# A change to a kernel

A Trainium2 kernel in raw Bass. Each change is traced through the code before it is run; then its result is given, and at the end why.

## The inputs

From the reference program:

~~~python
D_MODEL = 2048
BATCH = 1
SEQ = 256
DEPTH = 1
DEC_BATCH = 8
DEC_SEQ = 4
PAST_LEN = 256
PAGE_SIZE = 128
HEAD_DIM = 128
N_HEADS_TOTAL = D_MODEL // HEAD_DIM
N_HEADS_B = N_HEADS_TOTAL // 2
N_GROUPS_A = N_HEADS_TOTAL - N_HEADS_B
W_B = N_HEADS_B * HEAD_DIM
W_A = N_GROUPS_A * HEAD_DIM
D_MIX = W_A + W_B
CHUNK = 128
MOBA_BLOCK = 256
MOBA_TOPK = 3
MOBA_GATHER_ROWS = 64
NUM_BUCKETS = 32
MAX_DISTANCE = 1024
CONV_W = 3
D_FF = ((8 * D_MODEL // 3 + 127) // 128) * 128
ALPHA = (2 * DEPTH) ** 0.25
BETA = (8 * DEPTH) ** -0.25
LN_EPS = 1e-5
NEG_INF = -1e30
kernel_name = 'hymba_gmlp_moba_convffn_decoder_step'
_drawn_inputs = setup_inputs
def setup_inputs(seed: int = 0) -> dict:
    key = jax.random.key(seed)
    ks = jax.random.split(key, 32)
    f32 = jnp.float32
    n_pages = PAST_LEN // PAGE_SIZE
    n_used = DEC_BATCH * n_pages
    n_phys = n_used + max(1, n_used // 4)
    def nrm(k, shape, s):
        return jax.random.normal(k, shape, f32) * s
    page_table = jax.random.permutation(ks[0], n_phys)[:n_used].reshape(DEC_BATCH, n_pages).astype(jnp.int32)
    return {
        'x_prompt': nrm(ks[1], (BATCH, SEQ, D_MODEL), 1.0),
        'x_sample': nrm(ks[2], (DEC_BATCH, DEC_SEQ, D_MODEL), 1.0),
        'cache_k': nrm(ks[3], (DEPTH, n_phys, PAGE_SIZE, N_HEADS_B, HEAD_DIM), 1.0),
        'cache_v': nrm(ks[4], (DEPTH, n_phys, PAGE_SIZE, N_HEADS_B, HEAD_DIM), 1.0),
        'state_ffn_conv': nrm(ks[5], (DEPTH, DEC_BATCH, CONV_W - 1, 2 * D_FF), 1.0),
        'page_table': page_table,
        'c_prompt': nrm(ks[6], (BATCH, D_MODEL), 1.0),
        'c_sample': nrm(ks[7], (DEC_BATCH, D_MODEL), 1.0),
        'w_ada': nrm(ks[8], (DEPTH, D_MODEL, 6 * D_MODEL), 0.5 * D_MODEL ** -0.5),
        'b_ada': nrm(ks[9], (DEPTH, 6 * D_MODEL), 0.02),
        'w_in': nrm(ks[10], (DEPTH, D_MODEL, 3 * W_B + 2 * W_A), D_MODEL ** -0.5),
        'ln_sgu_g': 1.0 + nrm(ks[11], (DEPTH, W_A), 0.1),
        'ln_sgu_b': nrm(ks[12], (DEPTH, W_A), 0.02),
        'w_s': nrm(ks[13], (DEPTH, N_GROUPS_A, CHUNK, CHUNK), CHUNK ** -0.5),
        'b_s': 1.0 + nrm(ks[14], (DEPTH, N_GROUPS_A, CHUNK), 0.1),
        'rel_bias': nrm(ks[15], (NUM_BUCKETS, N_HEADS_B), 0.5),
        'norm_a_g': 1.0 + nrm(ks[16], (DEPTH, W_A), 0.1),
        'norm_b_g': 1.0 + nrm(ks[17], (DEPTH, W_B), 0.1),
        'w_out': nrm(ks[18], (DEPTH, D_MIX, D_MODEL), BETA * D_MIX ** -0.5),
        'ln1_g': 1.0 + nrm(ks[19], (DEPTH, D_MODEL), 0.1),
        'ln1_b': nrm(ks[20], (DEPTH, D_MODEL), 0.02),
        'w_up': nrm(ks[21], (DEPTH, D_MODEL, 2 * D_FF), D_MODEL ** -0.5),
        'w_conv': nrm(ks[22], (DEPTH, CONV_W, 2 * D_FF), CONV_W ** -0.5),
        'b_conv': nrm(ks[23], (DEPTH, 2 * D_FF), 0.02),
        'w_down': nrm(ks[24], (DEPTH, D_FF, D_MODEL), BETA * D_FF ** -0.5),
        'ln2_g': 1.0 + nrm(ks[25], (DEPTH, D_MODEL), 0.1),
        'ln2_b': nrm(ks[26], (DEPTH, D_MODEL), 0.02),
    }
def setup_inputs(seed=0):
    import zlib
    import numpy as np
    out = dict(_drawn_inputs(seed))
    spreads = {}
    factors = {'ln_sgu_b': 2.905,
     'b_s': 6.115,
     'norm_a_g': 5.522,
     'norm_b_g': 5.584,
     'ln1_b': 2.878,
     'b_conv': 8.0,
     'ln2_b': 2.907}
    for name, (base, spread) in spreads.items():
        noise = np.random.default_rng([zlib.crc32(name.encode()), seed]).standard_normal(out[name].shape)
        drawn = base * np.exp(spread * noise) if base else spread * noise
        out[name] = __import__('jax').numpy.asarray(drawn.astype(out[name].dtype))
    for name, factor in factors.items():
        out[name] = (out[name] * factor).astype(out[name].dtype)
    return out
~~~

## The kernel

This version passes the check below. Parts that the changes do not touch are left out, as marked.

~~~python
import math
from contextlib import ExitStack
import concourse.bass as bass
import numpy as np
from concourse import mybir
F32 = mybir.dt.float32
F32R = mybir.dt.float32r
I32 = mybir.dt.int32
ALU = mybir.AluOpType
ACT = mybir.ActivationFunctionType
AX = mybir.AxisListType
P = 128
D = 2048
SEQ = 256
NSEQ, TOK = 8, 4
SAMP = NSEQ * TOK
ROWS = SEQ + SAMP
HEADS = 8
# ... lines 19 to 21 left out
KT = D // P
FT = FF // P
BUCKETS, MAXDIST = 32, 1024
# ... lines 25 to 29 left out
CW = UW - 2
# ... lines 31 to 34 left out
SLAB = 2 * 4 * P
RING = 4
AHEAD = 3
# ... lines 38 to 53 left out
IN_SLABS = in_slabs()
# ... lines 55 to 101 left out
V_ADA, V_G1, V_B1, V_NA, V_NB, V_G2, V_B2, V_CONV = 0, 96, 112, 128, 136, 144, 160, 176
V_SG = V_CONV + 4 * 2 * FT
V_SB = V_SG + HEADS
V_ALL = V_SB + HEADS
# ... lines 106 to 109 left out
def buckets(n):
    nf = np.maximum(n, 1).astype(np.float32)
    half = BUCKETS // 2
# ... lines 113 to 131 left out
class Steps:
    def __init__(self, eng, sem):
        self.eng, self.sem, self.n, self.it, self.per, self.start = eng, sem, 0, None, 0, 0
    def link(self, ins):
        self.n += 1
        ins.then_inc(self.sem, 1)
        self.eng.wait_ge(self.sem, self.n if self.it is None else self.it * self.per + self.n)
# ... lines 139 to 144 left out
def decoder_layer_program(nc, io, n_phys):
    with ExitStack() as ctx:
        base = (nc.sbuf_base + 31) // 32 * 32
        ctx.enter_context(nc.sbuf_tensor("arena", [P, SBUF_BYTES // 4], F32))
        top = 0
        def place(name, shape, dt=F32, over=None):
            nonlocal top
            size = (4 * int(np.prod(shape[1:])) + 31) // 32 * 32
            offset = top if over is None else over
            if over is None:
                top += size
            assert offset + size <= SBUF_BYTES - 32, (name, offset + size)
            return nc.alloc_sbuf_tensor_at(name, shape, dt, offset=base + offset), offset
        T = KT * ROWS
        xT, _ = place("xT", [P, T])
        hH, o_h = place("hH", [P, T], F32R)
        hL, o_hl = place("hL", [P, T], F32R)
        modT, _ = place("modT", [P, 96 * MODS])
        vec, _ = place("vec", [P, V_ALL])
        cst, _ = place("cst", [P, C_ALL])
        ones, _ = place("ones", [P, P])
        cT, _ = place("cT", [P, KT * 32])
        raw, _ = place("raw", [P, RING * SLAB])
        wH, _ = place("wH", [P, RING * SLAB], F32R)
        wL, _ = place("wL", [P, RING * SLAB], F32R)
        ada, _ = place("ada", [P, RING * 1024])
        adaS, _ = place("adaS", [P, 512])
# ... lines 172 to 174 left out
        small, _ = place("small", [P, 160])
        cw, _ = place("cw", [P, 16])
        pages, _ = place("pages", [1, 16], I32)
        S4, o_s4 = place("S4", [P, 4 * ROWS])
# ... lines 179 to 184 left out
        mix, _ = place("mix", [P, 32 * ROWS], F32R, over=o_proj)
        adaX, _ = place("adaX", [P, 2 * 1024], over=o_h + 4 * H_SLOTS * ROWS)
        adaY, _ = place("adaY", [P, 2 * 1024], over=o_hl + 4 * H_SLOTS * ROWS)
        H32, _ = place("H32", [P, 4 * ROWS], over=o_v)
        hot, _ = place("hot", [BUCKETS + 1, REL_N], over=o_vn)
        rbias, _ = place("rbias", [BUCKETS + 1, HEADS], over=o_vn + 1568)
        bvec, _ = place("bvec", [HEADS, 2 * REL_N], over=o_vn + 1632)
        RRb, _ = place("RRb", [P, ROWS], over=o_vas)
        RRa, _ = place("RRa", [P, SEQ], over=o_hl + 17408)
        RRd, _ = place("RRd", [P, SAMP], over=o_h + 4384)
        VA0, _ = place("VA0", [P, 1024], over=o_h)
        VA1, _ = place("VA1", [P, 1024], over=o_hl)
        Lp, _ = place("Lp", [P, 2 * 384], over=o_va)
        Pp, _ = place("Pp", [P, 2 * 384], over=o_va + 3072)
        PTp, _ = place("PTp", [P, 2 * 384], over=o_va + 6144)
        BS, _ = place("BS", [P, 1024], over=o_vn)
        SG, _ = place("SG", [SAMP, 1024], over=o_s4)
        SH, _ = place("SH", [SAMP, 1024], over=o_past)
        SBi, _ = place("SBi", [P, 2 * ROWS], over=o_h)
        E4, _ = place("E4", [P, 2 * TOK], over=o_h + 2304)
        Qm, _ = place("Qm", [P, 2 * 256], over=o_h + 2336)
        Ls, _ = place("Ls", [P, 2 * ROWS], over=o_h + 4608)
        PTs, _ = place("PTs", [P, 4 * P], over=o_h + 6912)
        TB, _ = place("TB", [P, HEADS * 256], over=o_h + 9216)
        PN, _ = place("PN", [SAMP, 2 * P], over=o_h + 17408)
        KV0, _ = place("KV0", [P, 2048], over=o_hl + 9216)
        KV1, _ = place("KV1", [P, 2048], over=o_hl)
        KV2, _ = place("KV2", [P, 2048], over=o_h + 9216)
        PTm, _ = place("PTm", [P, 2 * 512], over=o_ws)
        OS, _ = place("OS", [P, 2 * P], over=o_bd)
        top = region
        ffH, o_ffH = place("ffH", [P, 16 * ROWS], F32R)
        ffL, o_ffL = place("ffL", [P, 16 * ROWS], F32R)
        U, _ = place("U", [P, 4 * UW])
        CV, o_cv = place("CV", [P, 4 * CW])
# ... lines 220 to 227 stand in the diff
        ps = ctx.enter_context(nc.psum_tensor("ps", [P, 8, 512], F32))
        bias_rows = nc.dram_tensor("bias_rows", [2 * HEADS, REL_N], F32, kind="Internal").ap()
        ident = cst[:, C_ID:C_ID + P]
        KV3, _ = place("KV3", [P, 2048], over=o_v)
        c_rows, _ = place("c_rows", [P, KT * MODS], over=o_v + 4 * 4 * ROWS)
        KV = (KV0, KV1, KV2, KV3)
        def sem(name):
            return ctx.enter_context(nc.semaphore(name))
        raw_in = [sem(f"raw_in{i}") for i in range(RING)]
        ada_in = [sem(f"ada_in{i}") for i in range(ADA_RING)]
        hi_done = sem("hi_done")
        split_done = sem("split_done")
        used = sem("used")
        tile_done = sem("tile_done")
        ada_used = sem("ada_used")
        bank_full = [sem(f"bank_full{i}") for i in range(8)]
        bank_free = [sem(f"bank_free{i}") for i in range(8)]
        dve_step = sem("dve_step")
        small_in, rest_in, bias_in, gate_in, past_in = sem("small_in"), sem("rest_in"), sem("bias_in"), sem("gate_in"), sem("past_in")
        x_in, x_rest_in, c_in = [sem("x_in0"), sem("x_in1"), sem("x_in2")], sem("x_rest_in"), sem("c_in")
        c_zeroed, c_silu, ones_set = sem("c_zeroed"), sem("c_silu"), sem("ones_set")
        adaS_ready = sem("adaS_ready")
        h32_early, h32_first, h32_one, hH_first, h_first = sem("h32_early"), sem("h32_first"), sem("h32_one"), sem("hH_first"), sem("h_first")
        hi_first, lo_first = sem("hi_first"), sem("lo_first")
        h32_ready, hH_ready, h_ready = sem("h32_ready"), sem("hH_ready"), sem("h_ready")
        gelu_ready, ws_ready = sem("gelu_ready"), sem("ws_ready")
        bvec_stored = sem("bvec_stored")
        sgu_in, table_in = sem("sgu_in"), sem("table_in")
        var_ready, va_sd, va_rs, va_ready, gm_ready = sem("var_ready"), sem("va_sd"), sem("va_rs"), sem("va_ready"), sem("gm_ready")
        vas_done = sem("vas_done")
        logit_ready, exp_ready, prob_ready = sem("logit_ready"), sem("exp_ready"), sem("prob_ready")
        kv_in, kv_used = [sem("kv_in0"), sem("kv_in1"), sem("kv_in2"), sem("kv_in3")], sem("kv_used")
        qm_ready, ptm_ready, pages_in, tails_stored = sem("qm_ready"), sem("ptm_ready"), sem("pages_in"), sem("tails_stored")
        s_logit, s_exp, s_prob = sem("s_logit"), sem("s_exp"), sem("s_prob")
        sq_part, sq_ready, m_ready, mH_ready, m_split = (
# ... lines 263 to 269 stand in the diff
            sem("conv_ready"), sem("silu_ready"), sem("ff32_ready"), sem("ffH_ready"), sem("ff_ready"))
        k_stored, v_stored, va_stored, stored = sem("k_stored"), sem("v_stored"), sem("va_stored"), sem("stored")
        taken, done = [1] * 5 + [0] * 3, [0] * 8
        JOBS = {}
        def take(pe, job, bank, it=0, per=0):
            if taken[bank]:
                pe.wait_ge(bank_free[bank], taken[bank] + it * per)
            JOBS[job] = (bank, done[bank], taken[bank], per)
            taken[bank] += 1
            return ps[:, bank, :]
        def fill(ins, job):
            done[JOBS[job][0]] += 1
            ins.then_inc(bank_full[JOBS[job][0]], 1)
        def filled(eng, job, it=0):
            bank, n, _, per = JOBS[job]
            eng.wait_ge(bank_full[bank], n + 1 + it * per)
            return ps[:, bank, :]
        def release(ins, job):
            ins.then_inc(bank_free[JOBS[job][0]], 1)
        def released(eng, job, it=0):
            bank, _, n, per = JOBS[job]
            eng.wait_ge(bank_free[bank], n + 1 + it * per)
        def tile(t, k, lo=0, hi=ROWS):
            return t[:, k * ROWS + lo:k * ROWS + hi]
        def tiles(t, k, n, lo=0, hi=ROWS):
            if isinstance(k, int):
                v = t[:, k * ROWS:(k + n) * ROWS]
            else:
                v = t[:, bass.ds(k * ROWS, n * ROWS)]
            return v.rearrange("p (k c) -> p k c", k=n)[:, :, lo:hi]
        def spread(ap, *dims):
            return bass.AP(ap.tensor, ap.offset, [list(ap.ap[0])] + [list(d) for d in dims])
# ... lines 302 to 334 left out
        def _(pe):
# ... lines 336 to 477 left out
            for i, (c, k, nk, p0, n, start, stop) in enumerate(IN_SLABS):
# ... lines 479 to 484 left out
                banks = [in_bank(c, p0 + t) for t in range(n)]
# ... lines 486 to 491 left out
                    fill(nc.tensor.matmul(b[0:HEADS, 0:REL_N], rbias[:, :], hot[:, :], start=True, stop=True), "bias")
# ... lines 493 to 533 left out
                fill(nc.tensor.matmul(b[:, P:3 * P], q(P, 2 * P), k(0, 2 * P), start=True, stop=True), ("S", h))
            def past_scores(n):
                pe.wait_ge(kv_in[n % 2], 32 * (n // 2 + 1))
                pe.wait_ge(qm_ready, n + 1)
                for h in range(HEADS):
                    hh, hq = divmod(h, 4)
                    keys = KV[n % 2][:, :].rearrange("p (g h c) -> p g h c", g=PAGES, h=HEADS)[:, :, h, :]
                    mm = nc.tensor.matmul(ps[32 * hq:32 * hq + 32, 6 + hh, 0:PAST], Qm[:, (n % 2) * 256 + h * 32:(n % 2) * 256 + (h + 1) * 32],
                                          keys, start=(n == 0), stop=(n == NSEQ - 1))
                mm.then_inc(kv_used, 1)
# ... lines 544 to 586 left out
            take(pe, "S past 1", 7)
            past_scores(0)
            turn_v(0, 1, 3)
            turn_v(1, 1, 4)
            turn_v(2, 1, 5)
# ... lines 592 to 599 stand in the diff
                if h == HEADS - 1:
                    past_scores(h)
                turn_probabilities(h - 1)
# ... lines 603 to 649 left out
                if t == 1 and kk == 2:
                    sum_squares("sum s", 4, 4, [RRb[:, SEQ:ROWS]], SEQ, ROWS)
            out_slab(15, between=sample_sum)
# ... lines 653 to 658 stand in the diff
                    for t in ((0, 1, 2, 3), (0, 1), (2, 3))[max(g - 2, 0)]:
                        mm = nc.tensor.transpose(b[0:n, t * P:(t + 1) * P], tile(S4, t, r * P, r * P + n), ident)
                    fill(mm, ("rows", ln, g, r))
            def spread_rows(ln):
                pe.wait_ge(ln_root, ln + 1)
                for j in range(2):
                    if j == 1:
                        pe.wait_ge(mean_ready, ln + 1)
                    b = take(pe, ("ln", ln, j), SPREAD_BANKS[ln][j])
                    for r in range(3):
                        n, at = P if r < 2 else SAMP, 142 + 3 * j + r
                        mm = nc.tensor.matmul(b[:, r * P:r * P + n], spread(small[0:n, at:at + 1], [0, P]), ident[0:n, 0:n], start=True, stop=True)
                    fill(mm, ("ln", ln, j))
# ... lines 672 to 686 stand in the diff
                    if g < 3:
                        if g == 0 and j == 0:
                            pe.wait_ge(m_split, 17)
# ... lines 690 to 715 left out
            def up_group(s, i0, job, it, per, halves=2, units=None, behind=None, turn=None):
                banks, deep = ([0, 1, 2, 3], 2) if halves == 2 else ([0, 2], 4)
# ... lines 718 to 735 left out
            for ph in range(3):
# ... lines 737 to 758 left out
                else:
                    for g in range(4):
                        for j in range(6):
# ... lines 762 to 767 left out
                            else:
                                part, k = 2 * (j // 3), 4 * (j % 3)
                                products(S_DN[2] + 18 + j, 18 + j, lambda kk: tile(ffH, k + kk), lambda kk: tile(ffL, k + kk), (part, part + 1),
                                         j % 3 == 0, j % 3 == 2, ktiles=4 if j % 3 < 2 else 3,
                                         taking=lambda t: take(pe, ("down", 2, 3, part + t), part + t))
                            if g and j == (2 if g < 3 else 0):
# ... lines 774 to 785 stand in the diff
                if not isinstance(s, int) or s >= RING:
                    sp.wait_ge(split_done, s - RING + 1)
                src = source[bass.ds(index, 1), :, :].rearrange("a p c -> (a p) c") if not isinstance(index, int) else source[index, :, :]
                sp.dma_start(raw[:, slot * SLAB:slot * SLAB + cols], src).then_inc(raw_in[slot], 16)
            def load_ada(a, slot):
                up = not isinstance(a, int)
                if up or a >= ADA_RING:
                    sp.wait_ge(ada_used, a - ADA_RING + 1)
                src = io["w_ada"][bass.ds(a, 1), :, :].rearrange("a p c -> (a p) c") if up else io["w_ada"][a, :, :]
                sp.dma_start(ada_slot(slot, up), src).then_inc(ada_in[slot], 16)
            def load_x(k, n):
                sp.dma_start(xT[:, k * ROWS:(k + n) * ROWS], io["xT"][:, k * ROWS:(k + n) * ROWS]).then_inc(x_in[k], 16)
# ... lines 798 to 850 left out
            for g in range(3):
                for j in range(6):
# ... lines 853 to 855 left out
                    else:
                        load(s, io["w_down_tail"], g, s % RING, SLAB // 2)
            for part in range(2):
                for j in range(2):
                    s = S_DN[2] + 18 + 3 * part + j
# ... lines 861 to 872 stand in the diff
            def eps_col(i):
                return small[:, 140 + i:141 + i]
            def hi(s, n4, slot, cols=SLAB):
                act.wait_ge(raw_in[slot], n4 * 16 + 16)
                if not isinstance(s, int) or s >= RING:
                    act.wait_ge(used, s - RING + 1)
                o = slot * SLAB
                nc.scalar.activation(wH[:, o:o + cols], raw[:, o:o + cols], ACT.Copy).then_inc(hi_done, 1)
# ... lines 881 to 883 left out
            def ada_copy(upto, bank=6, turn=None, cols=256):
# ... lines 885 to 887 left out
                nc.scalar.activation(adaS[:, 0:cols], ps[:, bank, 0:cols], ACT.Copy).then_inc(adaS_ready, 1)
# ... lines 889 to 891 left out
            def h_hi(p):
                act.wait_ge(h32_ready, p)
                nc.scalar.activation(tiles(hH, 2 * p % H_SLOTS, 2), tiles(H32, p % 2 * 2, 2), ACT.Copy).then_inc(hH_ready, 1)
# ... lines 895 to 904 left out
            def scale_va(r):
                n = P if r < 2 else SAMP
                nc.scalar.activation(va_rows(r), va_rows(r), ACT.Identity, scale=small[0:n, 42 + r:43 + r],
                                     bias=small[0:n, 45 + r:46 + r]).then_inc(va_ready, 1)
# ... lines 909 to 977 left out
            def attention():
# ... lines 979 to 1007 left out
                for hh in range(2):
                    e = nc.scalar.activation(Ls[:, hh * ROWS:(hh + 1) * ROWS], Ls[:, hh * ROWS:(hh + 1) * ROWS], ACT.Exp,
                                             bias=small[:, 58 + hh:59 + hh], accum_out=small[:, 60 + hh:61 + hh])
# ... lines 1011 to 1030 left out
                rows = b[:, 0:256].rearrange("p (h c) -> p h c", h=8)
# ... lines 1032 to 1038 left out
            def h_hi_one(k, samples, signal):
# ... lines 1040 to 1044 left out
                nc.scalar.activation(tile(hH, k, SEQ, ROWS), tile(H32, k, SEQ, ROWS), ACT.Copy).then_inc(signal, 1)
# ... lines 1046 to 1052 left out
            nc.scalar.activation(wH[:, 0:SLAB // 2], raw[:, 0:SLAB // 2], ACT.Copy).then_inc(hi_first, 1)
            h_hi_one(0, h32_first, hH_first)
            nc.scalar.activation(wH[:, SLAB // 2:SLAB], raw[:, SLAB // 2:SLAB], ACT.Copy).then_inc(hi_done, 1)
            def in_copy(i, t):
                c, p0 = IN_SLABS[i][0], IN_SLABS[i][3]
                in_filled(act, i, t)
                release(nc.scalar.activation(tile(proj, in_tile(c, p0 + t)), ps[:, in_bank(c, p0 + t), 0:ROWS], ACT.Copy), ("in", c, p0 + t))
# ... lines 1060 to 1062 left out
            for t in range(3, 8):
                in_copy(0, t)
            in_hi(2)
            for t in range(3, 8):
# ... lines 1067 to 1077 stand in the diff
                    in_hi(i + AHEAD)
                if i in TURN_AT:
                    unit_copy(TURN_AT[i])
                if i < 10 and IN_SLABS[i][2] == 2:
# ... lines 1082 to 1085 left out
                if i == 9:
                    act.dma_start(xT[:, 4 * ROWS:], io["xT"][:, 4 * ROWS:]).then_inc(x_rest_in, 16)
# ... lines 1088 to 1100 left out
                            copy_sum(g - 1, 0)
                        if g == 3 and j == 3:
                            copy_sum(3, 0)
# ... lines 1104 to 1112 stand in the diff
                    t = 2 * (g - 3)
                    y = nc.scalar.activation(tiles(xT, 12 + t, 2), tiles(S4, t, 2), ACT.Copy)
                y.then_inc(s4_copied, 1)
            out_rest()
            def deviation(ln):
                act.wait_ge(ln_var, ln + 1)
                nc.scalar.activation(small[:, 130:133], spread(small[:, 135:136], [2, 3]), ACT.Sqrt, bias=eps_col(1)).then_inc(ln_sd, 1)
            copy_sum(4, 0)
            deviation(0)
            def h2_of(k):
                s, o = (SC2 + k) * MODS, (SH2 + k) * MODS
                return nc.scalar.activation(tile(H2, k % 4, 0, SEQ), tile(xT, k, 0, SEQ), ACT.Identity,
                                            scale=modT[:, s:s + 1], bias=modT[:, o:o + 1])
            for k in range(2):
                act.wait_ge(xn_ready, k + 1)
# ... lines 1128 to 1130 left out
                nc.scalar.activation(tile(hH, k), tile(H2, k), ACT.Copy).then_inc(h2H, 1)
            for c in range(1, 8):
                act.wait_ge(xn_ready, c + 2)
# ... lines 1134 to 1145 left out
            def affine(c):
                for k in (2 * c, 2 * c + 1):
                    y = nc.scalar.activation(tile(xT, k), tile(xT, k), ACT.Identity, scale=vec[:, V_G1 + k:V_G1 + k + 1],
                                             bias=vec[:, V_B1 + k:V_B1 + k + 1])
                y.then_inc(x1_ready, 1)
            def up_rows(G, job, it, s_last, td, halves=2):
                banks = [0, 1, 2, 3] if halves == 2 else [0, 2]
# ... lines 1153 to 1170 left out
            for ph in range(3):
                s0, td, G0 = S_UP[ph], TD_UP[ph], GROUPS_BEFORE[ph]
                if ph == 0:
                    for u in range(2):
                        for i in range(1, 17):
                            half = i // 8 - 1
# ... lines 1177 to 1205 left out
                if ph < 2:
                    with act.Fori(0, 4) as g:
                        for i in range(1, 9):
# ... lines 1209 to 1214 stand in the diff
                            if 0 < q < 24 - AHEAD:
                                s = S_DN[2] + q + AHEAD
# ... lines 1217 to 1242 stand in the diff
            vec_tt, vec_ts, vec_stt = nc.vector.tensor_tensor, nc.vector.tensor_scalar, nc.vector.scalar_tensor_tensor
            def lo(s, slot, cols=SLAB):
                dve.wait_ge(hi_done, s + 1)
                o = slot * SLAB
                vec_tt(wL[:, o:o + cols], raw[:, o:o + cols], wH[:, o:o + cols].bitcast(F32), ALU.subtract).then_inc(split_done, 1)
# ... lines 1248 to 1268 left out
            def modulate(p):
# ... lines 1270 to 1273 left out
                scale, shift = mods(16 + k, 2)[1], mods(k, 2)[1]
# ... lines 1275 to 1293 left out
            def in_copy(i, t):
                c, p0 = IN_SLABS[i][0], IN_SLABS[i][3]
                in_filled(dve, i, t)
                release(nc.vector.tensor_copy(tile(proj, in_tile(c, p0 + t)), ps[:, in_bank(c, p0 + t), 0:ROWS]), ("in", c, p0 + t))
# ... lines 1298 to 1416 left out
            for i in range(2):
                for t in range(3):
# ... lines 1419 to 1432 stand in the diff
                    lo(i + 2, (i + 2) % RING)
                elif i < IN_N:
                    _, _, _, _, n, _, stop = IN_SLABS[i]
# ... lines 1436 to 1446 left out
                if i in TURN_AT:
                    q = TURN_AT[i]
                    _, n, first, second = MOD_UNITS[q]
                    mod_finish(("turn", q), (first, second), gate=q in GATE_UNITS, n=2 if n == HALF else 4)
                    if q == 3:
# ... lines 1452 to 1459 stand in the diff
                    release(nc.vector.tensor_copy(bvec[:, REL_N:2 * REL_N], b[0:HEADS, 0:REL_N]), "bias")
                sgu_step(i)
# ... lines 1462 to 1471 left out
            def fold_norm(half):
                k = 8 * half
                shift, scale, temp = mods_from(SH2 + k), mods_from(SC2 + k), mods_from(k)
# ... lines 1475 to 1616 left out
            rows = proj[:, 8 * ROWS:16 * ROWS].rearrange("p (k c) -> p c k", k=8)[:, SEQ:ROWS, :]
# ... lines 1618 to 1626 left out
            vec_tt(tiles(mix, 0, 8, SEQ, ROWS), m, tiles(mix, 8, 8, SEQ, ROWS).bitcast(F32), ALU.subtract).then_inc(m_split, 1)
            out_step(16)
            def residual(g, ln, job, gate_tile, td, s_last, at=0, n=4):
                if ln or g:
                    dve.wait_ge(s4_copied, 5 * ln + g)
# ... lines 1632 to 1640 left out
                vec_tt(x, x, tiles(xT, 4 * g + at, n, SEQ, ROWS), ALU.add).then_inc(s4_ready, 1)
            def row_statistics(g, ln):
                lo_col, hi_col = ((0, 512), (0, 256), (256, 512))[max(g - 2, 0)]
                for r in range(3):
# ... lines 1645 to 1659 stand in the diff
                ins.then_inc(ln_var, 1)
                dve.wait_ge(ln_sd, ln + 1)
# ... lines 1662 to 1668 stand in the diff
                steps.link(vec_tt(x, x, spread(b[:, 0:1], [0, 2], [1, ROWS]), ALU.mult))
            def centred(c):
                scaled(0, c)
                shifted(c)
            def shifted(c):
                b = filled(dve, ("ln", 0, 1))
                x = tiles(xT, 2 * c, 2)
                vec_tt(x, x, spread(b[:, 0:1], [0, 2], [1, ROWS]), ALU.add).then_inc(xn_ready, 1)
# ... lines 1677 to 1753 left out
            def gated(G, gg, halves):
# ... lines 1755 to 1757 left out
                rows = lambda x: spread(x[:, :, SEQ + 2:SEQ + 3], [CW, halves], [TOK + 2, NSEQ], [1, TOK])
# ... lines 1759 to 1782 left out
            for ph in range(3):
# ... lines 1784 to 1828 left out
                else:
                    for g in range(4):
                        for j in range(6):
# ... lines 1832 to 1837 left out
                            if 0 < q < 24 - AHEAD:
                                lo(s, s % RING, slab_columns(s))
                            if 0 < g < 3 and j == 3:
                                row_statistics(g - 1, 1)
# ... lines 1842 to 1855 stand in the diff
            pool.sem_inc(tails_ready, 1)
            pool.dma_start(cst[:, 0:P], io["cst"][:, 0:P]).then_inc(small_in, 16)
            pool.dma_start(vec[:, 0:V_G1], io["vec"][:, 0:V_G1]).then_inc(small_in, 16)
# ... lines 1859 to 1863 left out
            pool.dma_start(vec[:, V_G1:], io["vec"][:, V_G1:]).then_inc(rest_in, 16)
# ... lines 1865 to 1869 left out
            def load_rows(at, name, n):
                pool.dma_start(at[:, :], bass.AP(io[name].tensor, 0, [[0, n], [1, 1024]])).then_inc(sgu_in, 16)
# ... lines 1872 to 1892 left out
            rows = bias_rows.tensor
# ... lines 1894 to 1951 left out
                with pool.Fori(0, UP_GROUPS[ph]) as g:
                    group(g + GROUPS_BEFORE[ph], ("up", ph), g)
# ... lines 1954 to 1959 stand in the diff
            pool.wait_ge(va_stored, 16)
def kernel(**inputs):
# ... lines 1962 to 1993 left out
        _, n, first, second = unit
# ... lines 1995 to 1998 left out
        return np.concatenate([w_ada[tile_of(j), cols(t, 4)] for t in (first, second)], 1)
# ... lines 2000 to 2004 left out
    vec = np.concatenate([col(a["b_ada"]), col(a["ln1_g"]), col(a["ln1_b"]), col(a["norm_a_g"]), col(a["norm_b_g"]),
# ... lines 2006 to 2028 left out
    io = {k: nc.dram_tensor(k, v.shape, mybir.dt.from_np(v.dtype), kind="ExternalInput").ap() for k, v in arrays.items()}
    io.update({k: nc.dram_tensor(k, s, F32, kind="ExternalOutput").ap() for k, s in outs.items()})
    decoder_layer_program(nc, io, n_phys)
    r = run_bass_kernel_spmd(nc, [arrays], core_ids=[0]).results[0]
# ... lines 2033 to 2039 stand in the diff
    conv_s = f(tails[:, :, 2:].reshape(P, 2 * FT, NSEQ, 2).transpose(2, 3, 1, 0)).reshape(1, NSEQ, 2, 2 * FF)
    half = HEADS * P
    return (y_p.reshape(1, SEQ, D), y_s.reshape(NSEQ, TOK, D),
            f(kv_p[:, :half]).reshape(1, 1, SEQ, HEADS, P), f(kv_p[:, half:]).reshape(1, 1, SEQ, HEADS, P), conv_p,
            f(kv_s[:, :half]).reshape(1, NSEQ, TOK, HEADS, P), f(kv_s[:, half:]).reshape(1, NSEQ, TOK, HEADS, P),
            np.asarray(r["va"]).reshape(1, NSEQ, TOK, 1024), conv_s)
~~~

## The check

Each version is built for the chip and then run in the instruction-level simulator with its race detector on. The run must end, and the outputs must be finite and agree with the reference within bounds. A version can fail by a data race, a semaphore race, a deadlock, NaN or inf, wrong values, a read of memory that it has not written, or a refusal by the build. The simulator fills memory that was never written with NaN and refuses most reads of bytes that still belong to an earlier tile. The race detector takes semaphore waits and drains, with what follows from them, as order. Queue order serves between TensorE's matmuls and transposes, except in the row-tile case below; on another engine it does not order a compute instruction's write after an earlier compute instruction's read, whatever the distance. It also counts as data races, when nothing orders them, two engines on one PSUM bank and 32-partition quadrant, reads included; two matmuls from different row tiles of one tiling mode into one bank and quadrant; and two Pool instructions in which different Q7 cores both read or both write the same 16 partitions, the cores being counted from each operand's start partition. A wait on an engine's compute instruction covers its earlier compute instructions. Most reads of SBUF or PSUM bytes last written under another tensor's name are refused, padding included.

## Change 1, to the kernel above

~~~diff
--- before.py
+++ after.py
@@ -220,8 +220,10 @@
         SA, o_sa = place("SA", [P, 2 * CW])
         Ff, _ = place("Ff", [P, 2 * ROWS])
         E, _ = place("E", [P, 2 * FT * 18])
-        WN, _ = place("WN", [P, 12 * ROWS], over=o_h)
-        last_rows = [place(f"LR{r}", [n, 512], over=o_hl + 2048 * r)[0] for r, n in enumerate((P, P, SAMP))]
+        Y, _ = place("Y", [P, KT * SEQ], over=o_h)
+        sample_norm, _ = place("SN", [P, 2 * SAMP], over=o_h + 4 * KT * SEQ)
+        RW = [[place(f"RW{g}{r}", [P, 512], over=o_hl + 2048 * (2 * g + r))[0] for r in range(2)] for g in range(4)]
+        YS, _ = place("YS", [P, KT * SAMP], over=o_hl + 2048 * 8)
         H2, _ = place("H2", [P, 4 * ROWS], over=o_sa)
         adaF, _ = place("adaF", [P, 2 * 1024], over=o_ffH + 4 * 8 * ROWS)
         adaG, _ = place("adaG", [P, 2 * 1024], over=o_ffL + 4 * 8 * ROWS)
@@ -263,7 +265,9 @@
             sem("sq_part"), sem("sq_ready"), sem("m_ready"), sem("mH_ready"), sem("m_split"))
         s4_ready, s4_copied = sem("s4_ready"), sem("s4_copied")
         ln_var, ln_sd, ln_root, mean_ready = sem("ln_var"), sem("ln_sd"), sem("ln_root"), sem("mean_ready")
-        xn_ready, x1_ready, w_ready, y_ready, y_last = sem("xn_ready"), sem("x1_ready"), sem("w_ready"), sem("y_ready"), sem("y_last")
+        xn_ready, x1_ready, ya_ready, yd_ready = sem("xn_ready"), sem("x1_ready"), sem("ya_ready"), sem("yd_ready")
+        rows_kept, rows_a, rows_d, xs_ready, ys_step, ys_stored = (
+            sem("rows_kept"), sem("rows_a"), sem("rows_d"), sem("xs_ready"), sem("ys_step"), sem("ys_stored"))
         h2_prompt, h2_32, h2H, h2_ready = sem("h2_prompt"), sem("h2_32"), sem("h2H"), sem("h2_ready")
         pads_set, past_ready, tails_ready = sem("pads_set"), sem("past_ready"), sem("tails_ready")
         conv_ready, silu_ready, ff32_ready, ffH_ready, ff_ready = (
@@ -592,8 +596,8 @@
             for h in range(1, HEADS):
                 if h >= 2:
                     scores(h)
+                    past_scores(h - 1)
                     attend(h - 2)
-                    past_scores(h - 1)
                 out_slab(h - 1)
                 if h == 1:
                     new_scores()
@@ -653,6 +657,8 @@
             bursts_after(S_OUT + 15)
             def turn_rows(g, ln):
                 pe.wait_ge(s4_ready, 5 * ln + g + 1)
+                if ln and 0 < g < 4:
+                    pe.wait_ge(rows_kept, 2 * g)
                 for r, bank in enumerate((4, 5, 7)):
                     n = P if r < 2 else SAMP
                     b = take(pe, ("rows", ln, g, r), bank)
@@ -672,15 +678,31 @@
             def keep_turning(b, n):
                 for k in range(n):
                     nc.tensor.transpose(b[:, k % 4 * P:(k % 4 + 1) * P], ident, ident)
-            def turn_back(third):
-                for r in range(3):
+            def spread_samples():
+                pe.wait_ge(ln_root, 2)
+                pe.wait_ge(mean_ready, 2)
+                b = take(pe, ("ln", 1, 0), 7)
+                for j in range(2):
+                    at = 142 + 3 * j + 2
+                    mm = nc.tensor.matmul(b[:, j * SAMP:(j + 1) * SAMP], spread(small[0:SAMP, at:at + 1], [0, P]), ident[0:SAMP, 0:SAMP], start=True, stop=True)
+                fill(mm, ("ln", 1, 0))
+            def turn_back(g, r, banks, third=None):
+                if g in (0, 1):
+                    pe.wait_ge(rows_d, 2 * g + r + 1)
+                elif g == 2:
+                    pe.wait_ge(rows_a, r + 1)
+                else:
                     released(pe, ("rows", 1, 4, r))
-                for t in range(4):
-                    b = third if t == 2 else take(pe, ("back", t), (2, 3, 6, 4)[t])
-                    for r in range(3):
-                        n = P if r < 2 else SAMP
-                        mm = nc.tensor.transpose(b[:, r * P:r * P + n], last_rows[r][:, t * P:(t + 1) * P], ident[0:n, 0:n])
-                    fill(mm, ("back", t))
+                for half in range(2):
+                    if r == 0:
+                        b = third if third is not None and half == 0 else take(pe, ("back", g, half), banks[half])
+                    else:
+                        b = ps[:, banks[half], :]
+                    for t in range(2):
+                        k = 2 * half + t
+                        mm = nc.tensor.transpose(b[:, t * SEQ + r * P:t * SEQ + (r + 1) * P], RW[g][r][:, k * P:(k + 1) * P], ident)
+                    if r:
+                        fill(mm, ("back", g, half))
             for g in range(4):
                 for j in range(4):
                     s = S_OUT + 16 + 4 * g + j
@@ -774,12 +796,19 @@
                                 turn_rows(g - 1, 1)
                             if g == 3 and j == 3:
                                 turn_rows(3, 1)
-                    third = take(pe, ("back", 2), 6)
+                    third = take(pe, ("back", 2, 0), 6)
                     keep_turning(third, 5)
                     turn_rows(4, 1)
                     keep_turning(third, 14)
-                    spread_rows(1)
-                    turn_back(third)
+                    spread_samples()
+                    turn_back(0, 0, (0, 1))
+                    turn_back(3, 0, (2, 3))
+                    turn_back(0, 1, (0, 1))
+                    turn_back(3, 1, (2, 3))
+                    turn_back(1, 0, (4, 5))
+                    turn_back(2, 0, (6, 7), third)
+                    turn_back(1, 1, (4, 5))
+                    turn_back(2, 1, (6, 7), third)
         @block.sync
         def _(sp):
             def load(s, source, index, slot, cols=SLAB):
@@ -861,12 +890,11 @@
                     load(s, io["w_down"], 79 + 2 * part + j, s % RING)
                 s = S_DN[2] + 20 + 3 * part
                 load(s, io["w_down_last"], part, s % RING, 6 * P)
-            for c in (0, 1, 2, 3, 4, 6, 5, 7):
-                if c < 6:
-                    sp.wait_ge(y_ready, c + 1)
-                else:
-                    sp.wait_ge(y_last, c - 5)
-                sp.dma_start(io["yT"][:, c * 2 * ROWS:(c + 1) * 2 * ROWS], xT[:, c * 2 * ROWS:(c + 1) * 2 * ROWS]).then_inc(stored, 16)
+            for n in range(4):
+                for ready, g in ((yd_ready, n // 2), (ya_ready, 3 - n // 2)):
+                    c = 2 * g + n % 2
+                    sp.wait_ge(ready, n + 1)
+                    sp.dma_start(io["yT"][:, c * 2 * SEQ:(c + 1) * 2 * SEQ], Y[:, c * 2 * SEQ:(c + 1) * 2 * SEQ]).then_inc(stored, 16)
             sp.wait_ge(stored, 16 * 8)
         @block.scalar
         def _(act):
@@ -1067,11 +1095,14 @@
                 in_copy(1, t)
             in_hi(3)
             unit_copy(1)
-            in_copy(2, 3)
+            for t in range(4):
+                in_copy(2, t)
             h_hi_one(1, h32_one, hH_ready)
+            in_copy(2, 4)
+            in_copy(2, 5)
             in_hi(4)
-            for t in range(4, 8):
-                in_copy(2, t)
+            in_copy(2, 6)
+            in_copy(2, 7)
             in_hi(5)
             for i in range(3, IN_N + 1):
                 if 3 < i < IN_N:
@@ -1104,9 +1135,7 @@
             def copy_sum(g, ln):
                 act.wait_ge(s4_ready, 5 * ln + g + 1)
                 if ln:
-                    for t in range(4):
-                        k = 4 * g + t
-                        y = nc.scalar.activation(tile(xT, k), tile(S4, t), ACT.Copy, scale=vec[:, V_G2 + k:V_G2 + k + 1])
+                    y = nc.scalar.activation(YS[:, 4 * g * SAMP:4 * (g + 1) * SAMP].rearrange("p (k c) -> p k c", k=4), tiles(S4, 0, 4, SEQ, ROWS), ACT.Copy)
                 elif g < 3:
                     y = nc.scalar.activation(tiles(xT, 4 * g, 4), tiles(S4, 0, 4), ACT.Copy)
                 else:
@@ -1209,6 +1238,11 @@
                             hi_ahead(g * 8 + S_DN[ph], g * 2 + S_DN[ph] // 4, i)
                 else:
                     nc.scalar.activation(small[:, 153:154], eps_col(0), ACT.Sqrt)
+                    def keep_rows(g):
+                        for r in range(2):
+                            released(act, ("rows", 1, g, r))
+                            b = ps[:, (4, 5)[r], :]
+                            nc.scalar.activation(RW[g][r][:, :], b[:, :], ACT.Copy).then_inc(rows_kept, 1)
                     for g in range(4):
                         for j in range(6):
                             q = 6 * g + j
@@ -1217,26 +1251,38 @@
                                 hi(s, s // 4, s % 4, slab_columns(s))
                             if g and j == 0:
                                 copy_sum(g - 1, 1)
+                            if g and j == (3 if g < 3 else 1):
+                                keep_rows(g - 1)
+            act.wait_ge(s4_ready, 10)
+            nc.scalar.activation(YS[:, 12 * SAMP:].rearrange("p (k c) -> p k c", k=4), tiles(S4, 0, 4, SEQ, ROWS), ACT.Copy).then_inc(xs_ready, 1)
             deviation(1)
             act.wait_ge(mean_ready, 2)
-            def scale_last(r):
-                n, b = P if r < 2 else SAMP, filled(act, ("rows", 1, 4, r))
-                release(nc.scalar.activation(last_rows[r][:, :], b[0:n, :], ACT.Identity, scale=small[0:n, 142 + r:143 + r],
-                                             bias=small[0:n, 145 + r:146 + r]), ("rows", 1, 4, r))
-            for r in range(3):
-                scale_last(r)
-            b = filled(act, ("ln", 1, 1))
-            for k in range(12):
-                y = nc.scalar.activation(tile(WN, k), b[:, 0:ROWS], ACT.Identity, scale=vec[:, V_G2 + k:V_G2 + k + 1],
-                                         bias=vec[:, V_B2 + k:V_B2 + k + 1])
-                if k % 2:
-                    y.then_inc(w_ready, 1)
-            for t in range(4):
-                k, b = 12 + t, filled(act, ("back", t))
-                y = nc.scalar.activation(tile(xT, k), b[:, 0:ROWS], ACT.Identity, scale=vec[:, V_G2 + k:V_G2 + k + 1],
-                                         bias=vec[:, V_B2 + k:V_B2 + k + 1])
-                if t % 2:
-                    y.then_inc(y_last, 1)
+            def scale_rows(g, r):
+                if g == 3:
+                    source = filled(act, ("rows", 1, 4, r))
+                else:
+                    act.wait_ge(rows_kept, 2 * g + r + 1)
+                    source = RW[g][r][:, :]
+                ins = nc.scalar.activation(RW[g][r][:, :], source[:, 0:512], ACT.Identity, scale=small[:, 142 + r:143 + r], bias=small[:, 145 + r:146 + r])
+                if g == 3:
+                    release(ins, ("rows", 1, 4, r))
+                else:
+                    ins.then_inc(rows_a, 1)
+            def finish(g):
+                for t in range(4):
+                    k, b = 4 * g + t, filled(act, ("back", g, t // 2))
+                    y = nc.scalar.activation(Y[:, k * SEQ:(k + 1) * SEQ], b[:, t % 2 * SEQ:(t % 2 + 1) * SEQ], ACT.Identity,
+                                             scale=vec[:, V_G2 + k:V_G2 + k + 1], bias=vec[:, V_B2 + k:V_B2 + k + 1])
+                    if t % 2:
+                        y.then_inc(ya_ready, 1)
+            scale_rows(3, 0)
+            b = filled(act, ("ln", 1, 0))
+            release(nc.scalar.activation(sample_norm[:, :], b[:, 0:2 * SAMP], ACT.Copy), ("ln", 1, 0))
+            scale_rows(3, 1)
+            scale_rows(2, 0)
+            finish(3)
+            scale_rows(2, 1)
+            finish(2)
         @block.vector
         def _(dve):
             steps = Steps(dve, dve_step)
@@ -1419,14 +1465,11 @@
                     in_copy(i, t)
                 lo(i + 1, i + 1)
             lo(3, 3)
-            in_copy(2, 0)
-            in_copy(2, 1)
             mod_finish_one(1)
             modulate_one(1, h32_one)
             dve.wait_ge(h32_early, 2)
             dve.wait_ge(hH_ready, 1)
             vec_tt(tile(hL, 1), tile(H32, 1), tile(hH, 1).bitcast(F32), ALU.subtract).then_inc(h_ready, 1)
-            in_copy(2, 2)
             lo(4, 4 % RING)
             for i in range(3, IN_N + 1):
                 if i < 10 and IN_SLABS[i][2] == 2:
@@ -1452,8 +1495,9 @@
                         dve.wait_ge(x_rest_in, 16)
                     if q in PARTS:
                         modulate(PARTS[q][0])
-                if i < 10 and IN_SLABS[i][2] == 2:
-                    lo(i + AHEAD, (i + AHEAD) % RING)
+                if i in (3, 5, 8, 9):
+                    s = i + (AHEAD if i != 8 else 2)
+                    lo(s, s % RING)
                 if i == 13:
                     b = filled(dve, "bias")
                     nc.vector.tensor_copy(bvec[:, 0:REL_N], spread(b[0:HEADS, REL_N - 1:REL_N], [-1, REL_N]))
@@ -1645,15 +1689,12 @@
                     n, job, at = P if r < 2 else SAMP, ("rows", ln, g, r), 20 + 30 * r + 6 * g
                     b = filled(dve, job)
                     ins = nc.vector.bn_stats(small[0:n, at:at + 6], b[0:n, lo_col:hi_col])
-                    if ln == 0 or g < 4:
+                    if ln == 0 or g < 4 or r == 2:
                         release(ins, job)
                 return ins
             def normalise(ln):
-                ins = row_statistics(4, ln)
-                if ln:
-                    steps.link(ins)
-                else:
-                    released(dve, ("rows", ln, 4, 2))
+                row_statistics(4, ln)
+                released(dve, ("rows", ln, 4, 2))
                 for r in range(3):
                     n = P if r < 2 else SAMP
                     ins = nc.vector.bn_aggr(small[0:n, 134 + 2 * r:136 + 2 * r], small[0:n, 20 + 30 * r:50 + 30 * r])
@@ -1662,7 +1703,8 @@
                 nc.vector.reciprocal(small[:, 142:145], small[:, 130:133]).then_inc(ln_root, 1)
                 dve.wait_ge(ln_root, ln + 1)
                 vec_stt(small[:, 145:148], spread(small[:, 134:135], [2, 3]), -1.0, small[:, 142:145], ALU.mult, ALU.mult).then_inc(mean_ready, 1)
-                dve.wait_ge(s4_copied, (5, 8)[ln])
+                if ln == 0:
+                    dve.wait_ge(s4_copied, 5)
             def scaled(ln, c):
                 b = filled(dve, ("ln", ln, 0))
                 x = tiles(xT, 2 * c, 2)
@@ -1842,14 +1884,24 @@
                             if g == 3 and j in (1, 4):
                                 row_statistics(2 + j // 4, 1)
             normalise(1)
-            for c in range(3):
-                scaled(1, c)
-            for c in range(6):
-                dve.wait_ge(w_ready, c + 1)
-                x = tiles(xT, 2 * c, 2)
-                vec_tt(x, x, tiles(WN, 2 * c, 2), ALU.add).then_inc(y_ready, 1)
-                if c + 3 < 6:
-                    scaled(1, c + 3)
+            def scale_rows(g, r):
+                dve.wait_ge(rows_kept, 2 * g + r + 1)
+                dve.wait_ge(mean_ready, 2)
+                x = RW[g][r][:, :]
+                vec_ts(x, x, small[:, 142 + r:143 + r], small[:, 145 + r:146 + r], ALU.mult, ALU.add).then_inc(rows_d, 1)
+            def finish(g):
+                for t in range(4):
+                    k, b = 4 * g + t, filled(dve, ("back", g, t // 2))
+                    y = vec_ts(Y[:, k * SEQ:(k + 1) * SEQ], b[:, t % 2 * SEQ:(t % 2 + 1) * SEQ], vec[:, V_G2 + k:V_G2 + k + 1],
+                               vec[:, V_B2 + k:V_B2 + k + 1], ALU.mult, ALU.add)
+                    if t % 2:
+                        y.then_inc(yd_ready, 1)
+            scale_rows(0, 0)
+            scale_rows(0, 1)
+            scale_rows(1, 0)
+            finish(0)
+            scale_rows(1, 1)
+            finish(1)
         @block.gpsimd
         def _(pool):
             copy = nc.gpsimd.tensor_copy
@@ -1954,6 +2006,18 @@
             group(GROUPS_BEFORE[2] + 5, ("up tail",), 0, 1)
             pool.wait_ge(tails_ready, GROUPS_BEFORE[2] + 7)
             pool.dma_start(io["tails"][:, :], E[:, :]).then_inc(tails_stored, 16)
+            pool.wait_ge(s4_copied, 8)
+            pool.wait_ge(xs_ready, 1)
+            released(pool, ("ln", 1, 0))
+            ys = YS[:, :].rearrange("p (k c) -> p k c", k=KT)
+            for n, (other, op) in enumerate(((spread(sample_norm[:, 0:1], [0, KT], [1, SAMP]), ALU.mult),
+                                             (spread(sample_norm[:, SAMP:SAMP + 1], [0, KT], [1, SAMP]), ALU.add),
+                                             (spread(vec[:, V_G2:V_G2 + 1], [1, KT], [0, SAMP]), ALU.mult),
+                                             (spread(vec[:, V_B2:V_B2 + 1], [1, KT], [0, SAMP]), ALU.add))):
+                nc.gpsimd.tensor_tensor(ys, ys, other, op).then_inc(ys_step, 1)
+                pool.wait_ge(ys_step, n + 1)
+            pool.dma_start(io["yT"][:, KT * SEQ:], YS[:, :]).then_inc(ys_stored, 16)
+            pool.wait_ge(ys_stored, 16)
             pool.wait_ge(tails_stored, 16)
             pool.wait_ge(k_stored, 16)
             pool.wait_ge(v_stored, 16)
@@ -2033,7 +2097,9 @@
     def rows_of(t, n):
         x = t.reshape(P, n, ROWS).transpose(2, 1, 0).reshape(ROWS, n * P)
         return f(x[:SEQ]), f(x[SEQ:])
-    y_p, y_s = rows_of(np.asarray(r["yT"]), KT)
+    y = np.asarray(r["yT"])
+    y_p = f(y[:, :KT * SEQ].reshape(P, KT, SEQ).transpose(2, 1, 0).reshape(SEQ, D))
+    y_s = f(y[:, KT * SEQ:].reshape(P, KT, SAMP).transpose(2, 1, 0).reshape(SAMP, D))
     kv_p, kv_s = rows_of(np.asarray(r["kvT"]), 16)
     tails = np.asarray(r["tails"]).reshape(P, 2 * FT, 18)
     conv_p = f(tails[:, :, :2].transpose(2, 1, 0)).reshape(1, 1, 2, 2 * FF)
~~~

### Trace

1. The hunks in order.
 - Tensors: `WN`, `LR*` go. `Y` and `SN` sit over hH; eight `RW` tiles and `YS` sit over hL.
 - Semaphores: `w_ready`, `y_ready`, `y_last` go; `ya_ready`, `yd_ready`, `rows_kept`, `rows_a`, `rows_d`, `xs_ready`, `ys_step`, `ys_stored` come.
 - PE: `past_scores(h - 1)` moves ahead of `attend(h - 2)`; `turn_rows` gains a `rows_kept` wait; `spread_samples` and a new `turn_back` use banks 0-7.
 - SP: eight stores from `Y`.
 - ACT: takes `in_copy(2, 0..2)`; `copy_sum` copies samples only; `keep_rows`, `scale_rows`, `finish`.
 - DVE: loses those in_copies; `lo(10)` is rescheduled; release of r == 2; `scale_rows`, `finish`.
 - Pool: four tensor_tensor ops on `YS` and a store. Host: new yT layout.

2. Space. hH and hL are each 16·288·4 = 18432 bytes. `Y` is 16·256·4 = 16384, and SN adds 256, giving 16640. `RW` takes 8·2048 = 16384, and `YS` is 16·32·4 = 2048, ending at 18432 exactly. Nothing leaves its host region.

3. Could a write over hL race with the PE's last reads of it? RW[0] is written by `keep_rows(0)` at g=1, j=3, after `released(act, ("rows", 1, 0, r))`. That release follows DVE stats that waited for the PE transposes, which follow the phase's up matmuls in PE order. `YS` is first written after `s4_ready` reaches 6, which comes from down products that also follow the up ones. `Y` is written last. The chain orders all of them.

4. Banks 4 and 5 in `keep_rows`. For g=0, PE fills 4, 5, 7; DVE reads and releases; ACT copies 4 and 5 and raises `rows_kept` to 2. PE `turn_rows(1, 1)` waits for 2, `turn_rows(2, 1)` for 4, `turn_rows(3, 1)` for 6. ACT runs keep_rows(0), (1), (2), so 6 is reached. Is there a cycle at g=3? PE turns group 2 before the turn of group 3 (j == 3), DVE takes its statistics at j=1, ACT keeps at j=1, after its own `hi`. DVE's `lo` at that q needs only that earlier `hi`. No cycle appears.

5. Group 3 is never kept. Jobs g=3 and g=4 write columns 0:256 and 256:512 of the same banks, and g=4 is exempt from the `rows_kept` wait. `scale_rows(3, r)` therefore reads all 512 columns after `filled(("rows",1,4,r))` and `mean_ready` 2. DVE's reads of banks 4 and 5 precede `mean_ready`, so ACT and DVE do not meet in a bank.

6. Bank 7. `row_statistics(4, 1)` now releases r=2, and `normalise` waits on that release, which covers the earlier bn_stats. `take(("ln",1,0), 7)` waits for the same release. ACT releases it after copying into `sample_norm`; `("back",2,1)` waits for that. `released(pool, ("ln",1,0))` uses the same count. The matmul reads columns 144 and 147, rows 0:32, after `ln_root` 2 and `mean_ready` 2. Its K=32 tile shares a bank only with semaphore-separated jobs.

7. The final PE order by hand. (0,0) waits `rows_d` 1; (3,0) waits the release of rows 1,4,0; (0,1) waits `rows_d` 2; (3,1) the release of r=1; (1,0) `rows_d` 3 and banks 4, 5 released by both ACT scalings; (2,0) `rows_a` 1 and bank 7; (1,1) `rows_d` 4; (2,1) `rows_a` 2. DVE emits scale 00, 01, 10, then `finish(0)`, which needs only (0,1). ACT emits scale(3,0), the sample copy, scale(3,1), scale(2,0), then `finish(3)`, which needs (3,1). Both then scale their last row block and finish. Every wait has an earlier producer.

8. Is a fill count off, since take happens at r=0 and fill at r=1? Between them only other banks are filled, so `done[bank]` at take still names the right increment. Bank 6 is taken as `third`, and no fill intervenes. The fill on half's last transpose covers r=0's transposes, since matmuls complete in program order as the Trainium skill says of TensorE. These transposes overwrite and do not accumulate; `t * SEQ + r * P` covers 0..511.

9. S4 reuse. ACT copies only the samples now, so the prompt rows rely on PE's turns. DVE takes group 2's statistics at g=3, j=1, while `turn_rows(3, 1)` comes at j=3. For groups 0 and 1, statistics are at j=3 of the next group. The residual call sites are left out, but the old full copy never ordered PE's reads of S4 either, so that obligation is unchanged. `YS[12..15]` is copied after `s4_ready` 10, with both halves written.

10. Pool. It waits `s4_copied` 8 = 5+3, `xs_ready`, and the release. Shapes are [128,16,32] each, all SBUF, all from partition 0, fp32. `pool.wait_ge(ys_step, n + 1)` separates each in-place op, and covers the warning that consecutive Pool instructions are no barrier. V_G2 and V_B2 were loaded far earlier by a Pool DMA; ACT's affine with ln1 parameters from that same DMA precedes `s4_copied`. Result: x·r + m, ·G2, +B2, the right formula. `finish` does the same for prompts.

11. Stores. n=0..3: yd takes c 0,1,2,3; ya takes 6,7,4,5, in the order of `finish(3)` then `finish(2)`. Each engine increments twice per group, so n+1 matches. Eight stores give 128. The yT columns are 4096 + 512 = 4608; host reshapes agree.

12. `lo` schedule. If slabs 3, 5, 7, 9 have nk 2, the old code made lo 5,6 / 7,8 / 9,10 / 11,12. The new one makes 5,6 / 7,8 / 9 / 10 at i=8 / 11,12. Order and count hold, and slab 10 is not needed for i=8. IN_SLABS itself is left out; any other pattern would have duplicated a slab in the old code.

13. `in_copy(2, 0..2)` on ACT. It already waited for slab 2's tile 3 there, and slab 2 needs lo(2), which DVE emits earlier. The release lets PE retake the bank, so later DVE readers get order through a later fill.

14. `past_scores` moved. It needs `kv_in` and `qm_ready`; if Qm's producer waited on `attend(h-2)`, PE would block. Those lines are left out. Nothing printed shows such a tie: banks 6 and 7 are held by the accumulation, and `kv_used` comes from earlier calls.

15. The forecast is a pass. The riskiest new access is ACT's late read of banks 4 and 5 in `keep_rows`, closed by `pe.wait_ge(rows_kept, 2 * g)`. The residue is the unseen Qm producer and residual placement.

Verdict before the run: it passes the check (chance of passing: 82 in 100).

### Result

The version passed the check.

## Why change 1 passed

A near version failed with a data race:

~~~text
PsumBankConflict: PSUM bank conflict (core 0): DVE READ(ps) and the earlier Activation READ(ps) both use PSUM bank 4, partitions 0-31, and nothing orders them: the earlier instruction is Activation instruction #779 and engine DVE is only synchronized with Activation instructions through #778.
Prior Instruction I-10414 : ACT Activation wait:S[bank_full4]>=19 out=[dt.float32@RW00_112_set:[[512, 128], [1, 512]]] in=[dt.float32@ps_set+2048:[[4096, 128], [1, 512]], 0, 1, 0] func=ActivationFunctionType.Copy  update:S[rows_kept]++1
[cut]
~~~

From that version to this one (the hunks that bear on the fault; 13 others are left out):

~~~diff
--- before.py
+++ after.py
@@ -1236,5 +1241,6 @@
                     def keep_rows(g):
                         for r in range(2):
-                            b = filled(act, ("rows", 1, g, r))
+                            released(act, ("rows", 1, g, r))
+                            b = ps[:, (4, 5)[r], :]
                             nc.scalar.activation(RW[g][r][:, :], b[:, :], ACT.Copy).then_inc(rows_kept, 1)
                     for g in range(4):
~~~

The delicate place is the new `keep_rows`, where ACT reads banks 4 and 5 whole while DVE's `bn_stats` reads the same banks for the same `("rows", 1, g, r)` job. The check counts two engines on one PSUM bank and quadrant as a race, reads included.

`released(act, ("rows", 1, g, r))` makes ACT wait for `bank_free`, which DVE raises on that `bn_stats`. The other side is held by `pe.wait_ge(rows_kept, 2 * g)`: PE cannot refill the bank, and so DVE cannot get its next fill, until ACT has copied.

The near version had `b = filled(act, ("rows", 1, g, r))`. ACT and DVE then both waited for the same fill and neither for the other. Its message shows just that: I-10414 waits only `S[bank_full4]>=19`, writes `RW00` and updates `rows_kept`, and a DVE read of bank 4 is synchronized only through the ACT instruction before it. The DVE partner is cut; likely it is the `bn_stats` of group 0, since later DVE reads of the bank follow `rows_kept`.

The last job still uses `filled` in `scale_rows(3, r)`. There `act.wait_ge(mean_ready, 2)` protects it, because `normalise` waits for the r = 2 release, which covers the `bn_stats` on banks 4 and 5.

On a chip. No chip run of this version is shown, and a pass in the simulator leaves that open.

The trace in hindsight. The forecast was right. Steps 3 and 4 carry the deciding order: the release "follows DVE stats", then "DVE reads and releases; ACT copies 4 and 5". Neither says that two reads alone would collide.

Step 15 is false in calling the late read "closed by `pe.wait_ge(rows_kept, 2 * g)`". That line only holds PE's next transposes back; `released(act, ("rows", 1, g, r))` is what keeps ACT's read off DVE's, and it is the line the near version lacked.

Steps 12 and 14 rested on left-out lines: the pattern of `IN_SLABS`, and who produces `Qm`. Step 12 also goes too far in saying that any other pattern "would have duplicated a slab": with nk 2 at 4, 6 and 8, say, the two printed `lo` calls of the old loop repeat none. Step 9 left the residual call sites open. The pass settles all three for the simulator.

To carry over. When a second engine starts reading a PSUM bank and quadrant that another engine already reads, check that one of the two readers waits for the other's release, or for a later increment that covers the other's read (as `mean_ready` does in `scale_rows(3, r)`), and that they do not both wait just for the fill, and that the refill waits for both readers.
